# A change to a kernel

A Trainium2 kernel in raw Bass. Each change is traced through the code before it is run; then its result is given, and at the end why.

## The inputs

From the reference program:

~~~python
D_MODEL = 1024
BATCH = 1
SEQ = 256
DEPTH = 2
D_MIX = D_MODEL
CONV_CH = D_MIX // 2
SGU_CH = D_MIX - CONV_CH
CONV_GROUPS = 8
SGU_HEADS = 4
SGU_HEAD_DIM = SGU_CH // SGU_HEADS
CONV_WIDTH = 31
CHUNK = 128
D_IN = 2 * CONV_CH + 2 * SGU_CH
D_FF = 2816
N_EXPERTS = 8
TOP_K = 2
N_DENSE = (DEPTH + 1) // 2
N_MOE = DEPTH // 2
EPS = 1e-6
DEPTH_2 = 1
N_META = 16
BLOCK = 128
PAD = BLOCK - N_META
HEAD_DIM = 64
SB_HEADS = 8
SB_WIDTH = SB_HEADS * HEAD_DIM
SWA_Q_HEADS = 16
SWA_KV_HEADS = 2
SWA_GROUP = SWA_Q_HEADS // SWA_KV_HEADS
SWA_WIDTH = SWA_Q_HEADS * HEAD_DIM
SWA_KV_WIDTH = SWA_KV_HEADS * HEAD_DIM
WINDOW = 128
ROPE_THETA = 10000.0
RMS_EPS = 1e-6
SPLITS = (SB_WIDTH, SB_WIDTH, SB_WIDTH, SWA_WIDTH, SWA_KV_WIDTH, SWA_KV_WIDTH, SB_WIDTH, SWA_WIDTH, D_MODEL, D_MODEL)
IN_COLS = sum(SPLITS)
_drawn_inputs = setup_inputs
def setup_inputs(seed=0):
    out = dict(first_inputs(seed))
    for name, value in second_inputs(seed + 1).items():
        if name != "x":
            out[name + "_2"] = value
    return out
def setup_inputs(seed=0):
    import zlib
    import numpy as np
    out = dict(_drawn_inputs(seed))
    spreads = {}
    factors = {'conv_nb': 3.478,
     'sgu_nb': 3.863,
     'norm_gain_2': 7.977,
     'attn_sinks_2': 8.0,
     'final_norm_gain_2': 2.707}
    for name, (base, spread) in spreads.items():
        noise = np.random.default_rng([zlib.crc32(name.encode()), seed]).standard_normal(out[name].shape)
        drawn = base * np.exp(spread * noise) if base else spread * noise
        out[name] = __import__('jax').numpy.asarray(drawn.astype(out[name].dtype))
    for name, factor in factors.items():
        out[name] = (out[name] * factor).astype(out[name].dtype)
    return out
~~~

## The kernel

This version passes the check below. Parts that the changes do not touch are left out, as marked.

~~~python
import numpy as np
import concourse.bass as bass
from concourse import mybir
F32 = mybir.dt.float32
F32R = mybir.dt.float32r
BF16 = mybir.dt.bfloat16
I32 = mybir.dt.int32
ALU = mybir.AluOpType
ACT = mybir.ActivationFunctionType
AX = mybir.AxisListType
P = 128
T = 256
NB = T // P
D = 1024
KT = D // P
# ... lines 16 to 20 left out
FF = 2816
FT = FF // P
NE = 8
EPS = 1e-6
ITEMS = NE + (2 * T) // (P + 1)
NEG = -1e30
RAWS, SPLITS = 4, 3
RAWSB = 3
# ... lines 29 to 36 stand in the diff
BCH_IN, BCH_SB, BCH_SW, BCH_OUT = 20, 2, 4, 4
Q2W = 320
META = 16
HD = 64
# ... lines 41 to 44 left out
O_SBQ, O_SBK, O_SBV, O_SWQ = 0, 512, 1024, 1536
# ... lines 46 to 49 left out
def constants():
    i = np.arange(P)
    ident = np.eye(P)
    iota = np.tile(i[None, :], (P, 1))
    small = np.concatenate([ident, iota], 1)
# ... lines 55 to 63 left out
    mix = np.concatenate([causal, centre, mean8.reshape(P, -1), spread8.reshape(P, -1)], 1)
    before = (i[:, None] < i[None, :]).astype(float)
    e = np.arange(NE)
    earlier = np.tile((e[None, :] < e[:, None]).astype(float).reshape(1, -1), (P, 1))
    route = np.concatenate([before, np.ones((P, P)), earlier, np.tile(e[None, :], (P, 1))], 1)
# ... lines 69 to 74 left out
    half = HD // 2
    inv = np.float32(10000.0) ** (-np.arange(half, dtype=np.float32) / half)
    def angles(pos):
        a = pos.astype(np.float32)[:, None] * inv.astype(np.float32)[None, :]
        c, s = np.cos(a), np.sin(a)
        return np.concatenate([c, c], 1), np.concatenate([-s, s], 1)
    parts = [upto, -np.ones((P, P)), sbmask, np.concatenate([meta, own], 1), np.concatenate([prev, own], 1)]
# ... lines 82 to 89 stand in the diff
    def nbytes(shape, dt):
        return (int(np.prod(shape[1:])) * size[dt] + 31) // 32 * 32
    def place(name, shape, dt, cursor=None):
        cur = at if cursor is None else cursor
        t = nc.alloc_sbuf_tensor_at(name, list(shape), dt, offset=cur[0])
        cur[0] += nbytes(shape, dt)
        return t
    ring_at = at[0]
    raw = place("raw", [P, RAWS, SLOT], F32)
    high = place("high", [P, SPLITS, SLOT], F32R)
    low = place("low", [P, SPLITS, SLOT], F32R)
# ... lines 101 to 107 left out
    xT_hi = place("xT_hi", [P, KT, T], F32R)
    xT_lo = place("xT_lo", [P, KT, T], F32R)
    gain = place("gain", [P, D], F32)
    small = place("small", [P, 2 * P], F32)
    ident, iota = small[:, 0:P], small[:, P:2 * P]
    eps = place("eps", [P, 1], F32)
# ... lines 114 to 122 stand in the diff
    assert R0 + 56320 <= nc.sbuf_usable_end, (R0, nc.sbuf_usable_end)
    xn = nc.alloc_sbuf_tensor_at("xn", [P, NB, D], F32, offset=R0)
    cur = [R0 + 8192]
# ... lines 126 to 151 left out
    cur = [R0]
# ... lines 153 to 156 left out
    cur = [R0]
    eT_hi = place("eT_hi", [P, FT, P], F32R, cur)
    eT_lo = place("eT_lo", [P, FT, P], F32R, cur)
    eh = place("eh", [P, FF], F32, cur)
# ... lines 161 to 170 stand in the diff
    earlier = croute[:, 2 * P:2 * P + NE * NE].rearrange("p (a b) -> p a b", a=NE)
    number = croute[:, 2 * P + NE * NE:]
    router = place("router", [P, KT, NE], F32, cur)
    router_hi = place("router_hi", [P, KT, NE], F32R, cur)
    router_lo = place("router_lo", [P, KT, NE], F32R, cur)
    assert cur[0] <= nc.sbuf_usable_end
    cur = [R0 + 22528]
# ... lines 178 to 181 left out
    chosen = place("chosen", [P, NB, NE], F32, cur)
    top = place("top", [P, NB], F32, cur)
    share = place("share", [P, NB, NE], F32, cur)
    total = place("total", [P, NB], F32, cur)
    place_in = place("place_in", [P, NB, NE], F32, cur)
    crowd = place("crowd", [P, NE], F32, cur)
    crowds = place("crowds", [P, NE, NE], F32, cur)
# ... lines 189 to 195 stand in the diff
    mT_lo = place("mT_lo", [P, KT, P], F32R, spare)
    swqT_at = [spare[0] - 8192]
# ... lines 198 to 200 left out
    cur = [R0]
# ... lines 202 to 221 left out
    cur = [work]
# ... lines 223 to 237 left out
    cur = [gates_at]
# ... lines 239 to 243 left out
    ps = nc.alloc_psum_tensor("ps", [P, 8, 512], F32)
    TP = (4, 5)
    DOWN = (6, 7, 0, 1)
    def f(t):
        return t.bitcast(F32)
    def sem(name):
        return nc.alloc_semaphore(name)
    w_landed = [sem(f"w_landed{s}") for s in range(RAWS)]
    hi_made, lo_made, w_used = sem("hi_made"), sem("lo_made"), sem("w_used")
    wb_landed = [sem(f"wb_landed{s}") for s in range(RAWSB)]
# ... lines 254 to 260 stand in the diff
    sumsq_made = [sem(f"sumsq_made{b}") for b in range(NB)]
# ... lines 262 to 281 left out
    router_hi_made, router_lo_made = sem("router_hi_made"), sem("router_lo_made")
# ... lines 283 to 300 stand in the diff
    def mixer_source(l, j):
        if j < 8:
            q, kh = Z_ORDER[j // 2], j % 2
# ... lines 304 to 313 left out
    wg_v = a["moe_wg"].rearrange("l e (t p) n -> (l e) p t n", p=P)
    wu_v = a["moe_wu"].rearrange("l e (t p) n -> (l e) p t n", p=P)
# ... lines 316 to 325 stand in the diff
    def slot_view(ring, s, rows, width, kt=None):
        return ring[:, s, 0:rows * width].rearrange("p (t n) -> p t n", t=rows)
    def load(sp, c, src):
        if c >= RAWS:
            sp.wait_ge(lo_made, c - RAWS + 1)
        rows, width = src.shape[1], src.shape[2]
        sp.dma_start(slot_view(raw, c % RAWS, rows, width), src).then_inc(w_landed[c % RAWS], 16)
    def load_item(sp, i, j, src):
        sp.wait_ge(lo_made, chunk(i, j - RAWS + 1))
        rows, width = src.shape[1], src.shape[2]
# ... lines 336 to 360 left out
    def three(out, xh, xl, wh, wl, first, last):
        nc.tensor.matmul(out, xh, wh, start=first, stop=False)
        nc.tensor.matmul(out, xh, wl, start=False, stop=False)
        return nc.tensor.matmul(out, xl, wh, start=False, stop=last)
    def row_product(hT, lT, tiles, s, acc_of, blocks, first, last, rings=None, done=None):
        hr, lr = rings or (high, low)
        wh, wl = (slot_view(r, s, len(tiles), D) for r in (hr, lr))
# ... lines 368 to 380 left out
        for n, t in enumerate(tiles):
            for b in range(blocks):
# ... lines 383 to 393 stand in the diff
    xm_landed, meta_sum, meta_std, meta_made = sem("xm_landed"), sem("meta_sum"), sem("meta_std"), sem("meta_made")
# ... lines 395 to 414 left out
    META_TILES = {1: (192, 320, 0), 2: (0, 320, 128), 3: (0, 320, 448), 4: (0, 256, 768), 8: (0, 256, 1024)}
    META_ORDER = sorted(META_TILES)
    SBO, SWO = O_SBQ, O_SWQ
# ... lines 418 to 433 left out
    def second_loads(sp, n_items):
# ... lines 435 to 438 left out
        for c in range(BCH_IN + BCH_SB + BCH_SW + BCH_OUT):
# ... lines 440 to 448 left out
            sp.dma_start(slot_view(rawb, c % RAWSB, src.shape[1], src.shape[2]), src).then_inc(wb_landed[c % RAWSB], 16)
        for b in range(NB):
            sp.wait_ge(xn_made, 2 * NORMS - 1 + b)
# ... lines 452 to 460 stand in the diff
        pool.wait_ge(second_landed, 32)
        pool.tensor_copy(sbm[:, :], csec[:, 2 * P:3 * P]).then_inc(masks_made, 1)
        pool.tensor_copy(swm[:, :, :], csec[:, 3 * P:7 * P].rearrange("p (b n) -> p b n", b=NB)).then_inc(masks_made, 1)
        pool.tensor_copy(identb[:, :], ident).then_inc(masks_made, 1)
    def second_scalar(act, n_items, prepare, norm_std, xt_high):
        steps = [0]
        def step(ins):
            steps[0] += 1
            ins.then_inc(act_steps, 1)
            act.wait_ge(act_steps, steps[0])
        made = [0]
        def high_upto(c):
            while made[0] <= min(c, 29):
                c1 = made[0]
                act.wait_ge(wb_landed[c1 % RAWSB], 16 * (c1 // RAWSB + 1))
                if c1 >= SPLITS:
                    act.wait_ge(bw_used, c1 - SPLITS + 1)
                n = words_b(c1)
# ... lines 479 to 485 stand in the diff
        nc.scalar.activation(xm_junk[:, :], xm[:, :], ACT.Square, accum_out=meta_s[:, 0:1]).then_inc(meta_sum, 1)
        act.wait_ge(meta_sum, 1)
        nc.scalar.activation(meta_s[:, 1:2], meta_s[:, 0:1], ACT.Sqrt, bias=eps[0:META, 0:1], scale=1.0 / D).then_inc(meta_std, 1)
# ... lines 489 to 614 left out
    def second_vector(dve, n_items, step, norm_sum, norm_apply, xt_low):
        made = [0]
        def low_upto(c):
            while made[0] <= min(c, 29):
                c1 = made[0]
                dve.wait_ge(bhi_made, c1 + 1)
                n = words_b(c1)
# ... lines 622 to 628 stand in the diff
        dve.wait_ge(meta_std, 1)
        dve.wait_ge(gain_b_landed, 16)
        step(nc.vector.reciprocal(meta_s[:, 2:3], meta_s[:, 1:2]))
        nc.vector.scalar_tensor_tensor(xm[:, :], xm[:, :], meta_s[:, 2:3], gain_b[0:META, :], ALU.mult, ALU.mult).then_inc(meta_made, 1)
# ... lines 633 to 642 left out
        for q in range(9):
            low_upto(q + 2)
            if q in META_TILES:
                lo, hi, to = META_TILES[q]
# ... lines 647 to 651 left out
        half = HD // 2
# ... lines 653 to 1021 left out
    with nc.Block() as block:
        @block.sync
        def _(sp):
            for b in range(NB):
                sp.dma_start(x[:, b, :], a["x"][0, b * P:b * P + P, :]).then_inc(x_landed[b], 16)
            sp.dma_start(gain[:, :], a["norm_mix"][0:1, :].to_broadcast([P, D])).then_inc(gain_landed[0], 16)
            sp.dma_start(small[:, :], a["c_small"]).then_inc(small_landed, 16)
            c = 0
            for l in range(2):
                for j in range(MIX_CHUNKS):
                    load(sp, c, mixer_source(l, j))
                    c += 1
                if l == 0:
# ... lines 1035 to 1045 stand in the diff
            with sp.Fori(NE, ITEMS) as i:
# ... lines 1047 to 1052 stand in the diff
        def _(pool):
            def load_gain(n, src):
                pool.wait_ge(xn_made, 2 * n)
                pool.dma_start(gain[:, :], src.to_broadcast([P, D])).then_inc(gain_landed[1], 16)
            def load_mix(l):
                rows = rows16[:, :]
                pool.dma_start(cmix[:, :], a["c_mix"]).then_inc(mix_landed, 16)
                pool.dma_start(rows[0:4, :], a["sgu_b"][l]).then_inc(mix_landed, 16)
                for n, name in enumerate(("conv_b", "conv_ng", "conv_nb")):
                    pool.dma_start(rows[4 + 4 * n:8 + 4 * n, :], a[name][l].rearrange("(t p) -> t p", p=P)).then_inc(mix_landed, 16)
# ... lines 1063 to 1091 left out
            pool.wait_ge(mix_landed, 16 * 18)
            diagonals(1)
# ... lines 1094 to 1099 stand in the diff
        def _(act):
            made = [0]
# ... lines 1102 to 1217 left out
            for b in range(NB):
                nc.scalar.activation(xn_hi[:, b, :], xn[:, b, :], ACT.Copy).then_inc(xs_hi, 1)
# ... lines 1220 to 1276 stand in the diff
            made = [0]
# ... lines 1278 to 1282 left out
            def step(ins):
                steps[0] += 1
                ins.then_inc(dve_steps, 1)
                dve.wait_ge(dve_steps, steps[0])
# ... lines 1287 to 1323 left out
            def mixer(l):
# ... lines 1325 to 1341 left out
                def conv(first_tap, last_tap):
                    for k in range(first_tap, last_tap):
                        for n, t in enumerate(DVE_TILES, base + len(DVE_TILES) * k):
# ... lines 1345 to 1349 left out
                            else:
                                dve.wait_ge(conv_step, n - len(DVE_TILES) + 1)
                                ins = nc.vector.scalar_tensor_tensor(yT[:, t, :], src, w, yT[:, t, :], ALU.mult, ALU.add)
# ... lines 1353 to 1371 left out
                for b in range(NB):
                    dve.wait_ge(sp_filled, 2 * l + b + 1)
                    dve.wait_ge(u_made, 2 * l + b + 1)
                    for hh in range(SH):
                        part = u[:, b, hh * P:hh * P + P]
                        ins = nc.vector.scalar_tensor_tensor(part, ps[:, b, hh * P:hh * P + P], cols[:, hh:hh + 1], part,
# ... lines 1378 to 1393 left out
                for m in range(2):
                    dve.wait_ge(rb_filled, 2 * l + m + 1)
                    dve.wait_ge(yc_made, 2 * l + m + 1)
                    nc.vector.tensor_tensor(yT[:, 2 * m:2 * m + 2, :], yT[:, 2 * m:2 * m + 2, :],
                                            ps[:, 3 - m, :].rearrange("p (t n) -> p t n", t=2), ALU.mult).then_inc(yn_made, 1)
                for m in range(2):
                    dve.wait_ge(cat_hi, 4 * l + 3 + m)
                    nc.vector.tensor_tensor(xT_lo[:, 2 * m:2 * m + 2, :], sq[:, 2 * m:2 * m + 2, :],
# ... lines 1402 to 1407 stand in the diff
                dve.wait_ge(x_landed[b], 16)
                norm_apply(0, xn, b)
# ... lines 1410 to 1415 left out
            for j in range(FFN_CHUNKS):
                low_upto(c0 + min(j + 2, FFN_CHUNKS + 1))
                if j < 16 and j % 2 == 1:
                    q = j // 2
                    for b in range(NB):
                        dve.wait_ge(w_used, MIX_CHUNKS + 2 * q + 2)
                        dve.wait_ge(silu_made, 2 * q + b + 1)
                        part = h[:, b, (q % 4) * TW:(q % 4) * TW + TW]
# ... lines 1424 to 1450 left out
            nc.vector.tensor_scalar(chosen[:, :, :], rank[:, :, :], 1.5, None, ALU.is_lt).then_inc(chosen_made, 1)
# ... lines 1452 to 1456 left out
            step(nc.vector.tensor_tensor(share[:, :, :], share[:, :, :],
                                         total[:, :].rearrange("p (b o) -> p b o", o=1).to_broadcast([P, NB, NE]), ALU.mult))
            dve.wait_ge(places_ready, 1)
            step(nc.vector.scalar_tensor_tensor(place_in[:, :, :], ps[:, 1, 0:NB * NE].rearrange("p (b e) -> p b e", b=NB), 1.0,
# ... lines 1461 to 1554 stand in the diff
                item(i, low_item)
            dve.wait_ge(routed, 1)
            n_items = dve.value_load(plan[0:1, 3:4], min_val=NE - 1, max_val=ITEMS - 1) + 1
# ... lines 1558 to 1567 stand in the diff
            def norm_transposes(n, tn, b):
# ... lines 1569 to 1728 left out
            nc.tensor.matmul(ps[:, 1, NE:2 * NE], before, chosen[:, 1, :], start=True, stop=False)
            nc.tensor.matmul(ps[:, 1, NE:2 * NE], ones, chosen[:, 0, :], start=False, stop=True)
            nc.tensor.matmul(ps[:, 1, 2 * NE:3 * NE], ones, chosen[:, 0, :], start=True, stop=False)
# ... lines 1732 to 1804 stand in the diff
            pe.wait_ge(routed, 1)
            n_items = pe.value_load(plan[0:1, 3:4], min_val=NE - 1, max_val=ITEMS - 1) + 1
# ... lines 1807 to 1815 stand in the diff
        "meta_tokens_2", "norm_gain_2", "w_in_2", "w_branch_sb_2", "w_branch_swa_2", "w_out_2", "attn_sinks_2",
# ... lines 1817 to 1831 left out
~~~

## The check

Each version is built for the chip and then run in the instruction-level simulator with its race detector on. The run must end, and the outputs must be finite and agree with the reference within bounds. A version can fail by a data race, a semaphore race, a deadlock, NaN or inf, wrong values, a read of memory that it has not written, or a refusal by the build. The simulator fills memory that was never written with NaN and refuses most reads of bytes that still belong to an earlier tile. The race detector takes semaphore waits and drains, with what follows from them, as order. Queue order serves between TensorE's matmuls and transposes, except in the row-tile case below; on another engine it does not order a compute instruction's write after an earlier compute instruction's read, whatever the distance. It also counts as data races, when nothing orders them, two engines on one PSUM bank and 32-partition quadrant, reads included; two matmuls from different row tiles of one tiling mode into one bank and quadrant; and two Pool instructions in which different Q7 cores both read or both write the same 16 partitions, the cores being counted from each operand's start partition. A wait on an engine's compute instruction covers its earlier compute instructions. Most reads of SBUF or PSUM bytes last written under another tensor's name are refused, padding included.

## Change 1, to the kernel above

~~~diff
--- before.py
+++ after.py
@@ -29,8 +29,10 @@
 SLOT = 3072
 MIX_CHUNKS = 12
 FFN_CHUNKS = 24
-GW = 704
 TW = 352
+HALF = FF // 2
+HT = FT // 2
+PIECES = ((0, 512), (512, 1024), (1024, HALF))
 LAYER_CHUNKS = MIX_CHUNKS + FFN_CHUNKS
 MOE0 = LAYER_CHUNKS + MIX_CHUNKS
 SLOTB = 2560
@@ -82,8 +84,9 @@
     for pos in (META + i, META + P + i, i):
         parts += angles(pos)
     second = np.concatenate(parts, 1)
+    zero = np.zeros((1, D))
     return {k: np.ascontiguousarray(v, dtype=np.float32) for k, v in
-            dict(c_small=small, c_mix=mix, c_route=route, c_second=second).items()}
+            dict(c_small=small, c_mix=mix, c_route=route, c_second=second, c_zero=zero).items()}
 def model_program(nc, a, out):
     at = [((nc.sbuf_base + 63) // 64) * 64]
     size = {F32: 4, F32R: 4, I32: 4, BF16: 2}
@@ -114,9 +117,10 @@
     sumsq = place("sumsq", [P, NB], F32)
     std = place("std", [P, NB], F32)
     rstd = place("rstd", [P, NB], F32)
-    items = place("items", [P, ITEMS + 1, 4], F32)
-    now = place("now", [P, 2], F32)
-    gates_now = place("gates_now", [P, 2], F32)
+    row_of = place("row_of", [P, 2, NB], F32)
+    row_idx = place("row_idx", [P, 2, NB], I32)
+    row_gate = place("row_gate", [P, 2, NB], F32)
+    turn = place("turn", [P, 2], F32)
     unused = place("unused", [P, 24], F32)
     plan = place("plan", [P, 4], I32)
     R0 = at[0]
@@ -161,10 +165,19 @@
     xn_hi = place("xn_hi", [P, NB, D], F32R, cur)
     xn_lo = place("xn_lo", [P, NB, D], F32R, cur)
     pick = place("pick", [P, NB, P], F32R, cur)
-    drop = place("drop", [P, NB, P], F32R, cur)
     assert cur[0] <= nc.sbuf_usable_end, cur
-    xe_hi, eo_hi = (xT_hi[:, 4 * n:4 * n + 4, :].rearrange("p a b -> p (a b)") for n in range(2))
-    xe_lo, eo_lo = (xT_lo[:, 4 * n:4 * n + 4, :].rearrange("p a b -> p (a b)") for n in range(2))
+    xe_hi = xT_hi[:, 0:4, :].rearrange("p a b -> p (a b)")
+    xe_lo = xT_lo[:, 0:4, :].rearrange("p a b -> p (a b)")
+    cur = [R0 + 33792]
+    second_at = [cur[0]]
+    xg = place("xg", [P, D], F32, cur)
+    eo = place("eo", [P, D], F32, cur)
+    y_first = place("y_first", [P, NB, D], F32, cur)
+    y_second = place("y_second", [P, NB, D], F32, second_at)
+    assert cur[0] <= nc.sbuf_usable_end, cur
+    xs = nc.dram_tensor("xs", ((ITEMS + 1) * P, D), F32, kind="Internal").ap()
+    ys = nc.dram_tensor("ys", (ITEMS * P, D), F32, kind="Internal").ap()
+    xs_v, ys_v = (t.rearrange("(i p) n -> i p n", p=P) for t in (xs, ys))
     cur = [nc.sbuf_usable_end // 32 * 32 - 2112]
     croute = place("croute", [P, 2 * P + NE * NE + NE], F32, cur)
     before, ones = croute[:, 0:P], croute[:, P:2 * P]
@@ -189,7 +202,11 @@
     crowd_at = place("crowd_at", [P, NE], F32, cur)
     which = place("which", [P, 3, NE], F32, cur)
     planf = place("planf", [P, 4], F32, cur)
-    dots = place("dots", [P, 3, 5, NE], F32, cur)
+    dots = place("dots", [P, 3, NE], F32, cur)
+    over = place("over", [P, NB, NE], F32, cur)
+    shift = place("shift", [P, NE], F32, cur)
+    dest = place("dest", [P, NB, NE], F32, cur)
+    same = place("same", [P, NB, NE], F32, cur)
     assert cur[0] <= R0 + 22528 + 11264, cur
     meta_kv = place("meta_kv", [P, 1280], F32, spare)
     mT_hi = place("mT_hi", [P, KT, P], F32R, spare)
@@ -254,7 +271,7 @@
     bhi_made, blo_made, bw_used = sem("bhi_made"), sem("blo_made"), sem("bw_used")
     x_landed = [sem(f"x_landed{b}") for b in range(NB)]
     gain_landed = [sem("gain0_landed"), sem("gain_landed")]
-    region_free = sem("region_free")
+    region_free, pool_steps = sem("region_free"), sem("pool_steps")
     small_landed, gain_b_landed = sem("small_landed"), sem("gain_b_landed")
     mix_landed, route_landed, second_landed = sem("mix_landed"), sem("route_landed"), sem("second_landed")
     eps_made = sem("eps_made")
@@ -283,18 +300,27 @@
     logits_ready, logit_made, expo_made = sem("logits_ready"), sem("logit_made"), sem("expo_made")
     chosen_made, places_ready, routed = sem("chosen_made"), sem("places_ready"), sem("routed")
     xs_hi, xs_lo = sem("xs_hi"), sem("xs_lo")
-    now_made, pick_made = sem("now_made"), sem("pick_made")
+    pick_made, rows_made = sem("pick_made"), sem("rows_made")
+    g0_filled, g0_hi, g0_freed = sem("g0_filled"), sem("g0_hi"), sem("g0_freed")
+    xs_zero, ys_zero, xs_landed, xg_landed = sem("xs_zero"), sem("ys_zero"), sem("xs_landed"), sem("xg_landed")
+    eo_made, eo_landed, moe_added = sem("eo_made"), sem("eo_landed"), sem("moe_added")
+    y_landed = [[sem(f"y_landed{r}{b}") for b in range(NB)] for r in range(2)]
     tp_filled, tp_hi, tp_freed = sem("tp_filled"), sem("tp_hi"), sem("tp_freed")
     esilu_made, emult_made = sem("esilu_made"), sem("emult_made")
-    eo_hi_made, eo_lo_made = sem("eo_hi_made"), sem("eo_lo_made")
     Z_ORDER = (1, 0, 3, 2)
     DVE_TILES = (0, 1, 3)
     PE_TILE = 2
     OUT_ROWS = (4, 6, 0, 2)
     def down_tiles(d):
         return range(3 * d, min(3 * d + 3, FT))
+    def half_tiles(d):
+        first = HT * (d // 4) + 3 * (d % 4)
+        return range(first, min(first + 3, HT * (d // 4 + 1)))
     def words(c):
-        j = (c - MOE0) % FFN_CHUNKS if c >= MOE0 else c % LAYER_CHUNKS - MIX_CHUNKS
+        if c >= MOE0:
+            j = (c - MOE0) % FFN_CHUNKS
+            return 2 * HALF if j < 16 else D * len(half_tiles(j - 16))
+        j = c % LAYER_CHUNKS - MIX_CHUNKS
         if j < 0:
             return 2048
         return 8 * TW if j < 16 else D * len(down_tiles(j - 16))
@@ -316,10 +342,11 @@
     wd_v = a["moe_wd"].rearrange("l e (t p) n -> (l e) p t n", p=P)
     def expert_source(e, j):
         if j < 16:
-            g, kh = j // 4, j % 2
-            w = wg_v if j % 4 < 2 else wu_v
-            return w[e, :, 4 * kh:4 * kh + 4, g * GW:g * GW + GW]
-        t = down_tiles(j - 16)
+            g, k = j // 4, 2 * (j % 4)
+            w = wg_v if g % 2 == 0 else wu_v
+            first = HALF * (g // 2)
+            return w[e, :, k:k + 2, first:first + HALF]
+        t = half_tiles(j - 16)
         return wd_v[e, :, t[0]:t[-1] + 1, :]
     def chunk(i, j):
         return MOE0 + FFN_CHUNKS * i + j
@@ -383,11 +410,12 @@
                 mm = products(n, t, b)
         return mm
     BATCHES = ((0, 4), (4, 8), (8, 11), (11, 15), (15, 19), (19, 22))
-    BATCH_GROUPS = (1, 2, 2, 3, 4, 4)
-    GATHER_AFTER = {19: (0, 1), 21: (2, 3)}
-    AFTER_T = {6: 0, 9: 1, 10: 2, 13: 3, 17: 4, 18: 5}
+    BATCH_BANKS = (6, 7, 6, 0, 1, 0)
+    FILLS = 8
+    X_AFTER = {20: (0, 1), 21: (1, 0)}
+    AFTER_T = {9: 0, 10: 1, 11: 2, 17: 3, 18: 4, 19: 5}
     def fill_no(i, pos):
-        return 16 * i + pos
+        return FILLS * i + pos
     def batch_of(tile):
         return next(n for n, (lo, hi) in enumerate(BATCHES) if lo <= tile < hi)
     NORMS = 7
@@ -452,9 +480,9 @@
             sp.dma_start(out[0, b * P:b * P + P, :], xn[:, b, :]).then_inc(out_written, 16)
         sp.wait_ge(out_written, 32)
     def second_small_loads(pool):
-        pool.wait_ge(region_free, 1)
         pool.memset(f(mT_hi[:, :, :]), 0.0).then_inc(mt_zero, 1)
         pool.memset(f(mT_lo[:, :, :]), 0.0).then_inc(mt_zero, 1)
+        pool.wait_ge(region_free, 1)
         pool.memset(sbkTm[:, :, :, :], 0.0).then_inc(mt_zero, 1)
         pool.dma_start(csec[:, :], a["c_second"]).then_inc(second_landed, 16)
         pool.dma_start(sinks[:, :], a["attn_sinks_2"][0:1, :].to_broadcast([P, SWH])).then_inc(second_landed, 16)
@@ -479,7 +507,7 @@
                 nc.scalar.activation(highb[:, c1 % SPLITS, 0:n], rawb[:, c1 % RAWSB, 0:n], ACT.Copy).then_inc(bhi_made, 1)
                 made[0] += 1
         prepare(ACT.Sqrt)
-        act.wait_ge(tp_freed, fill_no(n_items, 4))
+        act.wait_ge(moe_added, 3)
         norm_std(4, 0)
         norm_std(4, 1)
         act.wait_ge(xm_landed, 16)
@@ -622,7 +650,7 @@
                 nc.vector.tensor_tensor(lowb[:, c1 % SPLITS, 0:n], rawb[:, c1 % RAWSB, 0:n], f(highb[:, c1 % SPLITS, 0:n]),
                                         ALU.subtract).then_inc(blo_made, 1)
                 made[0] += 1
-        dve.wait_ge(tp_freed, fill_no(n_items, 4))
+        dve.wait_ge(moe_added, 4)
         norm_sum(4)
         norm_apply(4, x, 0)
         norm_apply(4, x, 1)
@@ -1035,11 +1063,27 @@
                     for j in range(FFN_CHUNKS):
                         load(sp, c, ffn_source(j))
                         c += 1
+                        if 4 <= j < 16:
+                            zero = a["c_zero"][0:1, :].to_broadcast([P, D])
+                            sp.dma_start(xs_v[j - 4, :, :], zero).then_inc(xs_zero, 16)
+                            if j < 15:
+                                sp.dma_start(ys_v[j - 4, :, :], zero).then_inc(ys_zero, 16)
+            def load_tokens(i):
+                if isinstance(i, int):
+                    sp.wait_ge(xs_landed, 16 * 2 * NB)
+                    sp.wait_ge(g0_filled, 4)
+                else:
+                    sp.wait_ge(tp_filled, fill_no(i, 0))
+                sp.dma_start(xg[:, :], xs_v[i + 1, :, :]).then_inc(xg_landed, 16)
             for j in range(FFN_CHUNKS):
+                if j == 12:
+                    load_tokens(0)
                 load(sp, c, expert_source(0, j))
                 c += 1
             with sp.Fori(1, NE) as i:
                 for j in range(FFN_CHUNKS):
+                    if j == 12:
+                        load_tokens(i)
                     load_item(sp, i, j, expert_source(i, j))
             sp.wait_ge(routed, 1)
             n_items = sp.value_load(plan[0:1, 3:4], min_val=NE - 1, max_val=ITEMS - 1) + 1
@@ -1047,6 +1091,8 @@
                 with sp.If(i < n_items):
                     e = sp.value_load(plan[0:1, bass.ds(i - NE, 1)], min_val=0, max_val=NE - 1)
                     for j in range(FFN_CHUNKS):
+                        if j == 12:
+                            load_tokens(i)
                         load_item(sp, i, j, expert_source(e, j))
             second_loads(sp, n_items)
         @block.gpsimd
@@ -1094,6 +1140,25 @@
             sgu_gain(1)
             load_gain(3, a["norm_ffn"][1:2, :])
             load_gain(4, a["norm_final"].rearrange("(o d) -> o d", o=1))
+            pool.wait_ge(rows_made, 1)
+            pool.wait_ge(xs_zero, 16 * (ITEMS + 1))
+            for r in range(2):
+                for b in range(NB):
+                    pool.indirect_dma_start(xs, bass.IndirectOffsetOnAxis(row_idx[:, r, b:b + 1], 0), xn[:, b, :],
+                                            None).then_inc(xs_landed, 16)
+            pool.wait_ge(routed, 1)
+            n_items = pool.value_load(plan[0:1, 3:4], min_val=NE - 1, max_val=ITEMS - 1) + 1
+            for r, y in enumerate((y_first, y_second)):
+                pool.wait_ge(eo_landed, 16 * (n_items + r))
+                if r == 0:
+                    pool.wait_ge(g0_filled, 4)
+                else:
+                    pool.wait_ge(tp_filled, fill_no(n_items, 0))
+                pool.tensor_tensor(turn[:, r:r + 1], eps[:, :], eps[:, :], ALU.add).then_inc(pool_steps, 1)
+                pool.wait_ge(pool_steps, r + 1)
+                for b in range(NB):
+                    pool.indirect_dma_start(y[:, b, :], None, ys,
+                                            bass.IndirectOffsetOnAxis(row_idx[:, r, b:b + 1], 0)).then_inc(y_landed[r][b], 16)
             second_small_loads(pool)
             load_gain(5, a["final_norm_gain_2"].rearrange("(o d) -> o d", o=1))
         @block.scalar
@@ -1220,57 +1285,65 @@
             prepare(ACT.Exp)
             act.wait_ge(logit_made, 1)
             nc.scalar.activation(share[:, :, :], share[:, :, :], ACT.Exp).then_inc(expo_made, 1)
-            def gathered_high(fill, p):
-                act.wait_ge(tp_filled, fill + 1)
-                nc.scalar.activation(xe_hi[:, p * 2 * P:(p + 1) * 2 * P], ps[:, TP[p % 2], 0:2 * P], ACT.Copy).then_inc(tp_hi, 1)
-            def item(i, mh, finish):
+            def item(i, mh):
                 first = isinstance(i, int)
                 if not first:
                     mh(i, 0)
                     mh(i, 1)
-                if not first:
                     finish(i)
                 mh(i, 2)
                 for j in range(3, FFN_CHUNKS + 2):
                     if j < FFN_CHUNKS:
                         mh(i, j)
                     c = j - 2
-                    if c < 16 and c % 4 == 1:
-                        g = c // 4
+                    if c in (3, 11):
+                        half = c // 8
                         act.wait_ge(w_used, chunk(i, c) + 1)
-                        if first and g == 0:
+                        if first and half == 0:
                             act.wait_ge(routed, 1)
-                        for t in range(2):
-                            nc.scalar.activation(eh[:, g * GW + t * TW:g * GW + t * TW + TW], ps[:, t, 0:TW],
+                        for t, (lo, hi) in enumerate(PIECES):
+                            nc.scalar.activation(eh[:, half * HALF + lo:half * HALF + hi], ps[:, t, 0:hi - lo],
                                                  ACT.Silu).then_inc(esilu_made, 1)
                     if c in AFTER_T:
                         n = AFTER_T[c]
                         lo, hi = BATCHES[n]
-                        act.wait_ge(tp_filled, fill_no(i, 6 + n) + 1)
+                        act.wait_ge(tp_filled, fill_no(i, n) + 1)
+                        if first and n == 0:
+                            act.wait_ge(xs_landed, 16 * 2 * NB)
                         nc.scalar.activation(eT_hi[:, lo:hi, :].rearrange("p t n -> p (t n)"),
-                                             ps[:, TP[n % 2], 0:(hi - lo) * P], ACT.Copy).then_inc(tp_hi, 1)
-                    for p in GATHER_AFTER.get(c, ()):
-                        gathered_high(fill_no(i, 12 + p), p)
-            def finish(i):
+                                             ps[:, BATCH_BANKS[n], 0:(hi - lo) * P], ACT.Copy).then_inc(tp_hi, 1)
+                    if c in X_AFTER:
+                        part, bank = X_AFTER[c]
+                        act.wait_ge(tp_filled, fill_no(i, 6 + part) + 1)
+                        nc.scalar.activation(xe_hi[:, part * 4 * P:(part + 1) * 4 * P], ps[:, bank, :], ACT.Copy).then_inc(tp_hi, 1)
+            def finish(i, last=False):
                 act.wait_ge(w_used, chunk(i, 0))
+                act.wait_ge(eo_landed, 16 * i)
+                if last:
+                    for b in range(NB):
+                        act.wait_ge(y_landed[0][b], 16)
                 for half in range(2):
-                    nc.scalar.activation(eo_hi[:, half * 512:half * 512 + 512], ps[:, 6 + half, :], ACT.Copy).then_inc(eo_hi_made, 1)
+                    nc.scalar.activation(eo[:, half * 512:half * 512 + 512], ps[:, 6 + half, :], ACT.Copy).then_inc(eo_made, 1)
+                act.wait_ge(eo_made, 2 * i)
+                act.dma_start(ys_v[i - 1, :, :], eo[:, :]).then_inc(eo_landed, 16)
             def static_high(i, j):
                 if chunk(0, j) >= made[0]:
                     high_upto(chunk(0, j))
             def high_item(i, j):
                 make_high_item(act, i, j)
+            act.wait_ge(ys_zero, 16 * ITEMS)
             for p in range(4):
-                gathered_high(p, p)
-            item(0, static_high, finish)
+                act.wait_ge(g0_filled, p + 1)
+                nc.scalar.activation(xe_hi[:, p * 2 * P:(p + 1) * 2 * P], ps[:, TP[p % 2], 0:2 * P], ACT.Copy).then_inc(g0_hi, 1)
+            item(0, static_high)
             with act.Fori(1, NE) as i:
-                item(i, high_item, finish)
+                item(i, high_item)
             act.wait_ge(routed, 1)
             n_items = act.value_load(plan[0:1, 3:4], min_val=NE - 1, max_val=ITEMS - 1) + 1
             with act.Fori(NE, ITEMS) as i:
                 with act.If(i < n_items):
-                    item(i, high_item, finish)
-            finish(n_items)
+                    item(i, high_item)
+            finish(n_items, last=True)
             second_scalar(act, n_items, prepare, norm_std, xt_high)
         @block.vector
         def _(dve):
@@ -1402,6 +1475,7 @@
                                             f(xT_hi[:, 2 * m:2 * m + 2, :]), ALU.subtract).then_inc(cat_lo, 1)
                 low_upto(c0 + MIX_CHUNKS)
             nc.vector.memset(eps[:, :], EPS).then_inc(eps_made, 1)
+            nc.vector.memset(row_of[:, :, :], 0.0).then_inc(eo_landed, 16)
             dve.wait_ge(x_landed[1], 16)
             norm_sum(0)
             for b in range(NB):
@@ -1461,94 +1535,75 @@
                                                 chosen[:, :, :], ALU.add, ALU.mult))
             step(nc.vector.tensor_scalar(place_in[:, :, :], place_in[:, :, :], -1.0, None, ALU.add))
             step(nc.vector.tensor_scalar(crowd[:, :], ps[:, 1, NB * NE:(NB + 1) * NE], P + 0.5, None, ALU.is_gt))
-            for b in range(NB):
-                step(nc.vector.tensor_copy(items[:, 0:NE, b], place_in[:, b, :]))
-                step(nc.vector.tensor_copy(items[:, 0:NE, 2 + b], share[:, b, :]))
-            def add_scattered(pos, half):
-                for b in range(NB):
-                    part = x[:, b, half * 512:half * 512 + 512]
-                    dve.wait_ge(tp_filled, pos + b + 1)
-                    nc.vector.scalar_tensor_tensor(part, ps[:, TP[b], :], gates_now[:, b:b + 1], part, ALU.mult,
-                                                   ALU.add).then_inc(tp_freed, 1)
-            def finish(i):
-                for half in range(2):
-                    dve.wait_ge(eo_hi_made, 2 * i + half - 1)
-                    nc.vector.tensor_tensor(eo_lo[:, half * 512:half * 512 + 512], ps[:, 6 + half, :],
-                                            f(eo_hi[:, half * 512:half * 512 + 512]), ALU.subtract).then_inc(eo_lo_made, 1)
-            def select(i):
-                row = items[:, i:i + 1, :] if isinstance(i, int) else items[:, bass.ds(i, 1), :]
-                nc.vector.tensor_copy(now[:, :], row[:, 0, 0:2]).then_inc(now_made, 1)
-                dve.wait_ge(now_made, 2 * i + 1)
-                for b in range(NB):
-                    nc.vector.tensor_scalar(pick[:, b, :], iota, now[:, b:b + 1], None, ALU.is_equal).then_inc(pick_made, 1)
-            def gathered_low(i, p):
-                dve.wait_ge(tp_hi, 10 * i + p + 1)
-                nc.vector.tensor_copy(xe_lo[:, p * 2 * P:(p + 1) * 2 * P], ps[:, TP[p % 2], 2 * P:4 * P]).then_inc(tp_freed, 1)
             def item(i, ml):
                 first = isinstance(i, int)
-                row = items[:, i:i + 1, :] if first else items[:, bass.ds(i, 1), :]
                 ml(i, 0)
                 ml(i, 1)
-                if not first:
-                    finish(i)
                 ml(i, 2)
                 for j in range(3, FFN_CHUNKS + 2):
                     if j < FFN_CHUNKS:
                         ml(i, j)
                     c = j - 2
-                    if c < 16 and c % 4 == 3:
-                        g = c // 4
+                    if c in (7, 15):
+                        half = c // 8
                         dve.wait_ge(w_used, chunk(i, c) + 1)
-                        for t in range(2):
-                            dve.wait_ge(esilu_made, 8 * i + 2 * g + t + 1)
-                            part = eh[:, g * GW + t * TW:g * GW + t * TW + TW]
-                            nc.vector.tensor_tensor(part, part, ps[:, 2 + t, 0:TW], ALU.mult).then_inc(emult_made, 1)
-                    if c == 3 and not first:
-                        add_scattered(fill_no(i, 0), 0)
-                    if c == 4 and not first:
-                        add_scattered(fill_no(i, 2), 1)
-                    if c == 4:
-                        if not first:
-                            dve.wait_ge(tp_freed, fill_no(i, 3) + 1)
-                        nc.vector.tensor_copy(gates_now[:, :], row[:, 0, 2:4]).then_inc(now_made, 1)
-                        dve.wait_ge(now_made, 2 * i + 2)
-                    if c == 5:
-                        for b in range(NB):
-                            dve.wait_ge(tp_filled, fill_no(i, 4 + b) + 1)
-                            nc.vector.tensor_copy(drop[:, b, :], ps[:, TP[b], 0:P]).then_inc(tp_freed, 1)
+                        for t, (lo, hi) in enumerate(PIECES):
+                            dve.wait_ge(esilu_made, 6 * i + 3 * half + t + 1)
+                            part = eh[:, half * HALF + lo:half * HALF + hi]
+                            nc.vector.tensor_tensor(part, part, ps[:, 3 + t, 0:hi - lo], ALU.mult).then_inc(emult_made, 1)
                     if c in AFTER_T:
                         n = AFTER_T[c]
                         lo, hi = BATCHES[n]
-                        dve.wait_ge(tp_hi, 10 * i + 4 + n + 1)
-                        nc.vector.tensor_tensor(eT_lo[:, lo:hi, :].rearrange("p t n -> p (t n)"), ps[:, TP[n % 2], 0:(hi - lo) * P],
+                        dve.wait_ge(tp_hi, fill_no(i, n) + 1)
+                        nc.vector.tensor_tensor(eT_lo[:, lo:hi, :].rearrange("p t n -> p (t n)"),
+                                                ps[:, BATCH_BANKS[n], 0:(hi - lo) * P],
                                                 f(eT_hi[:, lo:hi, :]).rearrange("p t n -> p (t n)"),
                                                 ALU.subtract).then_inc(tp_freed, 1)
-                    if c == 16:
-                        select(i + 1)
-                    for p in GATHER_AFTER.get(c, ()):
-                        gathered_low(i + 1, p)
+                    if c in X_AFTER:
+                        part, bank = X_AFTER[c]
+                        dve.wait_ge(tp_hi, fill_no(i, 6 + part) + 1)
+                        words = slice(part * 4 * P, (part + 1) * 4 * P)
+                        nc.vector.tensor_tensor(xe_lo[:, words], ps[:, bank, :], f(xe_hi[:, words]), ALU.subtract).then_inc(tp_freed, 1)
             def static_low(i, j):
                 if chunk(0, j) >= made[0]:
                     low_upto(chunk(0, j))
             def low_item(i, j):
                 make_low_item(dve, i, j)
-            select(0)
+            for b in range(NB):
+                nc.vector.tensor_scalar(pick[:, b, :], iota, place_in[:, b, 0:1], None, ALU.is_equal).then_inc(pick_made, 1)
             for p in range(4):
-                gathered_low(0, p)
+                dve.wait_ge(g0_hi, p + 1)
+                nc.vector.tensor_copy(xe_lo[:, p * 2 * P:(p + 1) * 2 * P], ps[:, TP[p % 2], 2 * P:4 * P]).then_inc(g0_freed, 1)
+            def experts(row):
+                return row.rearrange("p (o e) -> p o e", o=1).to_broadcast([P, NB, NE])
+            def tokens(column):
+                return column.rearrange("p (b o) -> p b o", o=1).to_broadcast([P, NB, NE])
             step(nc.vector.tensor_tensor(crowds[:, :, :], crowd[:, :].rearrange("p (o e) -> p o e", o=1).to_broadcast([P, NE, NE]),
                                          earlier, ALU.mult))
             step(nc.vector.tensor_reduce(crowd_at[:, :], crowds[:, :, :], AX.X, ALU.add))
+            step(nc.vector.tensor_tensor(shift[:, :], crowd_at[:, :], number, ALU.subtract))
+            step(nc.vector.tensor_scalar(shift[:, :], shift[:, :], float(P), float(P * (NE - 1)), ALU.mult, ALU.add))
+            step(nc.vector.tensor_scalar(over[:, :, :], place_in[:, :, :], P - 0.5, None, ALU.is_gt))
+            step(nc.vector.tensor_tensor(dest[:, :, :], over[:, :, :], experts(shift[:, :]), ALU.mult))
+            step(nc.vector.tensor_tensor(dest[:, :, :], dest[:, :, :], place_in[:, :, :], ALU.add))
+            step(nc.vector.tensor_scalar(shift[:, :], number, float(P), 1.0, ALU.mult, ALU.add))
+            step(nc.vector.tensor_tensor(dest[:, :, :], dest[:, :, :], experts(shift[:, :]), ALU.add))
+            step(nc.vector.tensor_tensor(dest[:, :, :], dest[:, :, :], chosen[:, :, :], ALU.mult))
+            step(nc.vector.tensor_reduce(row_of[:, 1, :], dest[:, :, :], AX.X, ALU.max))
+            step(nc.vector.tensor_reduce(row_of[:, 0, :], dest[:, :, :], AX.X, ALU.add))
+            step(nc.vector.tensor_tensor(row_of[:, 0, :], row_of[:, 0, :], row_of[:, 1, :], ALU.subtract))
+            for r in range(2):
+                step(nc.vector.tensor_tensor(same[:, :, :], dest[:, :, :], tokens(row_of[:, r, :]), ALU.is_equal))
+                step(nc.vector.tensor_tensor(same[:, :, :], same[:, :, :], share[:, :, :], ALU.mult))
+                step(nc.vector.tensor_reduce(row_gate[:, r, :], same[:, :, :], AX.X, ALU.add))
+            step(nc.vector.tensor_scalar(row_of[:, :, :], row_of[:, :, :], -1.0, None, ALU.add))
+            nc.vector.tensor_copy(row_idx[:, :, :], row_of[:, :, :]).then_inc(rows_made, 1)
             for k in range(ITEMS - NE):
                 step(nc.vector.scalar_tensor_tensor(which[:, k, :], crowd_at[:, :], float(k), crowd[:, :], ALU.is_equal, ALU.mult))
-                for n, row in enumerate((place_in[:, 0, :], place_in[:, 1, :], share[:, 0, :], share[:, 1, :])):
-                    step(nc.vector.tensor_tensor_reduce(out=dots[:, k, n, :], in0=which[:, k, :], in1=row, scale=1.0, scalar=0.0,
-                                                        op0=ALU.mult, op1=ALU.add, accum_out=items[:, NE + k, n:n + 1]))
-                step(nc.vector.tensor_tensor_reduce(out=dots[:, k, 4, :], in0=which[:, k, :], in1=number, scale=1.0, scalar=0.0,
+                step(nc.vector.tensor_tensor_reduce(out=dots[:, k, :], in0=which[:, k, :], in1=number, scale=1.0, scalar=0.0,
                                                     op0=ALU.mult, op1=ALU.add, accum_out=planf[:, k:k + 1]))
-            step(nc.vector.tensor_scalar(items[:, NE:ITEMS, 0:NB], items[:, NE:ITEMS, 0:NB], -float(P), None, ALU.add))
             step(nc.vector.tensor_reduce(planf[:, 3:4], crowd[:, :], AX.X, ALU.add))
             step(nc.vector.tensor_scalar(planf[:, 3:4], planf[:, 3:4], float(NE - 1), None, ALU.add))
-            step(nc.vector.memset(items[:, ITEMS, :], -1.0))
             nc.vector.tensor_copy(plan[:, :], planf[:, :]).then_inc(routed, 1)
             item(0, static_low)
             with dve.Fori(1, NE) as i:
@@ -1558,10 +1613,13 @@
             with dve.Fori(NE, ITEMS) as i:
                 with dve.If(i < n_items):
                     item(i, low_item)
-            finish(n_items)
+            for r, y in enumerate((y_first, y_second)):
+                for b in range(NB):
+                    dve.wait_ge(y_landed[r][b], 16)
+                    nc.vector.scalar_tensor_tensor(x[:, b, :], y[:, b, :], row_gate[:, r, b:b + 1], x[:, b, :], ALU.mult,
+                                                   ALU.add).then_inc(moe_added, 1)
+                dve.wait_ge(moe_added, NB * (r + 1))
             nc.vector.memset(one[:, :], 1.0).then_inc(region_free, 1)
-            add_scattered(fill_no(n_items, 0), 0)
-            add_scattered(fill_no(n_items, 2), 1)
             second_vector(dve, n_items, step, norm_sum, norm_apply, xt_low)
         @block.tensor
         def _(pe):
@@ -1732,73 +1790,72 @@
             nc.tensor.matmul(ps[:, 1, 2 * NE:3 * NE], ones, chosen[:, 1, :], start=False, stop=True).then_inc(places_ready, 1)
             keep_warm(3, 36)
             pe.wait_ge(xs_lo, 2)
-            def scatter(first_fill, half):
-                c = slice(half * 512, half * 512 + 512)
-                for b in range(NB):
-                    pe.wait_ge(tp_freed, first_fill + b - 1)
-                    nc.tensor.matmul(ps[:, TP[b], :], drop[:, b, :], eo_hi[:, c], start=True, stop=False)
-                    nc.tensor.matmul(ps[:, TP[b], :], drop[:, b, :], eo_lo[:, c], start=False, stop=True).then_inc(tp_filled, 1)
-            def gather(fill, p):
-                if not isinstance(fill, int) or fill >= 2:
-                    pe.wait_ge(tp_freed, fill - 1)
+            def gather(p):
+                if p >= 2:
+                    pe.wait_ge(g0_freed, p - 1)
                 for part, base in ((xn_hi, 0), (xn_lo, 2 * P)):
                     for kk in range(2):
                         k = 2 * p + kk
                         for b in range(NB):
                             mm = nc.tensor.matmul(ps[:, TP[p % 2], base + kk * P:base + kk * P + P],
                                                   part[:, b, k * P:k * P + P], pick[:, b, :], start=(b == 0), stop=(b == 1))
+                mm.then_inc(g0_filled, 1)
+            def token_tiles(i, part, bank):
+                pe.wait_ge(xg_landed, 16 * (i + 1))
+                pe.wait_ge(tp_freed, fill_no(i, 5 + part))
+                for kk in range(4):
+                    k = 4 * part + kk
+                    mm = nc.tensor.transpose(ps[:, bank, kk * P:kk * P + P], xg[:, k * P:k * P + P], ident)
                 mm.then_inc(tp_filled, 1)
             def item(i):
                 first = isinstance(i, int)
                 for j in range(16):
-                    g, up, kh = j // 4, j % 4 // 2, j % 2
+                    g, up, half = j // 4, j // 4 % 2, j // 8
                     pe.wait_ge(lo_made, chunk(i, j) + 1)
                     if j == 0:
-                        pe.wait_ge(tp_freed, 4 if first else fill_no(i, 0))
-                    if kh == 0 and not (first and g == 0):
-                        pe.wait_ge(emult_made if up else esilu_made, 8 * i + 2 * g)
-                    wh, wl = (slot_view(r, j % SPLITS, 4, GW) for r in (high, low))
-                    for k in range(4):
-                        kt = 4 * kh + k
-                        for t in range(2):
-                            c = slice(t * TW, t * TW + TW)
-                            mm = three(ps[:, 2 * up + t, 0:TW], xe_hi[:, kt * P:kt * P + P], xe_lo[:, kt * P:kt * P + P],
-                                       wh[:, k, c], wl[:, k, c], kt == 0, kt == KT - 1)
+                        if first:
+                            pe.wait_ge(g0_freed, 4)
+                        else:
+                            pe.wait_ge(tp_freed, fill_no(i, 0))
+                    if j == 4 and not first:
+                        pe.wait_ge(emult_made, 6 * i)
+                    if j == 8:
+                        pe.wait_ge(esilu_made, 6 * i + 3)
+                    if j == 12:
+                        pe.wait_ge(emult_made, 6 * i + 3)
+                    wh, wl = (slot_view(r, j % SPLITS, 2, HALF) for r in (high, low))
+                    for k in range(2):
+                        kt = 2 * (j % 4) + k
+                        for t, (lo, hi) in enumerate(PIECES):
+                            mm = three(ps[:, 3 * up + t, 0:hi - lo], xe_hi[:, kt * P:kt * P + P], xe_lo[:, kt * P:kt * P + P],
+                                       wh[:, k, lo:hi], wl[:, k, lo:hi], kt == 0, kt == KT - 1)
                     mm.then_inc(w_used, 1)
-                    if j == 3 and not first:
-                        pe.wait_ge(eo_lo_made, 2 * i)
-                        scatter(fill_no(i, 0), 0)
-                    if j == 4 and not first:
-                        scatter(fill_no(i, 2), 1)
-                    if j == 5:
-                        for b in range(NB):
-                            pe.wait_ge(tp_freed, fill_no(i, 4 + b) - 1)
-                            nc.tensor.transpose(ps[:, TP[b], 0:P], f(pick[:, b, :]), ident).then_inc(tp_filled, 1)
                     hidden_transposes(i, j)
                 for d in range(8):
                     j = 16 + d
-                    tiles = down_tiles(d)
+                    tiles = half_tiles(d)
                     pe.wait_ge(lo_made, chunk(i, j) + 1)
-                    pe.wait_ge(tp_freed, fill_no(i, 6 + batch_of(tiles[-1])) + 1)
+                    pe.wait_ge(tp_freed, fill_no(i, max(batch_of(tiles[-1]), 2)) + 1)
                     row_product(eT_hi, eT_lo, tiles, j % SPLITS, lambda b, half: 6 + half, 1, d == 0,
                                 d == 7).then_inc(w_used, 1)
                     hidden_transposes(i, j)
-                    if j in GATHER_AFTER:
-                        pe.wait_ge(pick_made, 2 * i + 4)
-                        for p in GATHER_AFTER[j]:
-                            gather(fill_no(i, 12 + p), p)
+                    if j in X_AFTER:
+                        token_tiles(i, *X_AFTER[j])
             def hidden_transposes(i, j):
                 if j in AFTER_T:
                     n = AFTER_T[j]
                     lo, hi = BATCHES[n]
-                    pe.wait_ge(emult_made, 8 * i + 2 * BATCH_GROUPS[n])
-                    pe.wait_ge(tp_freed, fill_no(i, 6 + n) - 1)
+                    pe.wait_ge(emult_made, 6 * i + n + 1)
+                    if n < 2 and not isinstance(i, int):
+                        pe.wait_ge(eo_made, 2 * i)
+                    if n in (2, 5):
+                        pe.wait_ge(tp_freed, fill_no(i, n) - 1)
                     for t in range(lo, hi):
-                        mm = nc.tensor.transpose(ps[:, TP[n % 2], (t - lo) * P:(t - lo + 1) * P], eh[:, t * P:t * P + P], ident)
+                        mm = nc.tensor.transpose(ps[:, BATCH_BANKS[n], (t - lo) * P:(t - lo + 1) * P], eh[:, t * P:t * P + P], ident)
                     mm.then_inc(tp_filled, 1)
             pe.wait_ge(pick_made, 2)
             for p in range(4):
-                gather(p, p)
+                gather(p)
             item(0)
             with pe.Fori(1, NE) as i:
                 item(i)
@@ -1807,9 +1864,6 @@
             with pe.Fori(NE, ITEMS) as i:
                 with pe.If(i < n_items):
                     item(i)
-            pe.wait_ge(eo_lo_made, 2 * n_items)
-            scatter(fill_no(n_items, 0), 0)
-            scatter(fill_no(n_items, 2), 1)
             second_tensor(pe, n_items, norm_transposes)
 _INS = ["x", "norm_mix", "w_in", "conv_w", "conv_b", "conv_ng", "conv_nb", "sgu_ng", "sgu_nb", "sgu_w", "sgu_b", "w_out",
         "norm_ffn", "ffn_wg", "ffn_wu", "ffn_wd", "moe_router", "moe_wg", "moe_wu", "moe_wd", "norm_final",
~~~

### Trace

1. The diff, in order.
- Constants: GW goes; HALF=1408, HT=11 and PIECES (512, 512, 384) arrive; `c_zero` is a new constant.
- Placement: `items`, `now`, `gates_now` and `drop` go. `row_of`, `row_idx`, `row_gate`, `turn`, `xg`, `eo`, `y_first` and `y_second` come, with DRAM `xs` (12 blocks) and `ys` (11 blocks).
- Routing scratch: `dots` shrinks; `over`, `shift`, `dest` and `same` are added.
- Semaphores: g0_*, xs_*, ys_zero, xg_landed, eo_*, y_landed, moe_added, pool_steps.
- Chunks: `words`, `expert_source`, `half_tiles`; batches use banks 6,7,6,0,1,0; 8 fills per item.
- Pool: scatter, two gathers, mT memsets moved ahead of `region_free`.
- SP: zero DMAs, `load_tokens`. ACT, DVE and PE: item bodies rewritten, `finish` writes `ys`, tail adds y to x.

2. Space. eT_hi, eT_lo and eh take 3 x 11264 = 33792, so `xg` starts at R0+33792, `eo` at +37888, `y_first` at +41984, ending at 50176. That is below the asserted 56320. `y_second` takes 8192 bytes from 33792, exactly `xg` plus `eo`. The persistent pieces removed (192+32+32) exceed those added (4 x 32). In the routing area `dots` falls from 480 to 96 bytes and 224 are added. Space closes.

3. Chunk shapes. Gate/up: `w[e, :, k:k + 2, ...]` is 2 x 1408 = 2816 words, within SLOT 3072. Down: half_tiles gives 0-2, 3-5, 6-8, 9-10, 11-13, 14-16, 17-19, 20-21, at most 3072 words. `words` matches. Each piece is at most 512 fp32, one bank.

4. Row numbers. For a chosen pair, place p: dest = p + 128e + 1. If p >= 128, `shift` adds 128(crowd_at - e) + 896, giving p - 128 + 128(8 + crowd_at) + 1. The final `-1.0` makes it zero-based. Unchosen entries become 0, so max is the later row and sum minus max the earlier. All values are under 2^24, hence exact. `same` picks the gate before the subtraction. Block i of `xs` is item i, and ITEMS = 8 + 512//129 = 11, so rows stay in bounds; `xs_v[i + 1]` at i=10 reads block 11, which exists and is zeroed (j=4..15, 12 trips).

5. Can an `xs` or `ys` row be read unwritten? Pool waits `xs_zero` 192 before scattering; SP waits `xs_landed` 64 before the first read. ACT waits `ys_zero` 176 before writing. Every gathered `ys` row lies in an item that was run. Closed.

6. Do the four scatters, issued back to back, write one another's rows? The Trainium skill's DMA page says DMAs on one queue are not ordered and that indices within one DMA must be unique. Each (token, expert) pair has its own row by step 4, so the bytes are disjoint. Only a detector that charges each scatter with all of `xs` would object; nothing printed says it does. A residual risk.

7. PSUM, item i. Gate uses banks 0-2, up 3-5. PE j=4 waits `emult_made` 6i, j=8 `esilu_made` 6i+3, j=12 `emult_made` 6i+3; each covers the preceding readers. Batch 0 goes to bank 6 at j=9 after `eo_made` 2i, batch 1 to bank 7 likewise, batch 2 to bank 6 after tp_freed 8i+1. Down d=0 waits fill index max(0,2)+1, so 8i+3: batches 0-2 are out of banks 6 and 7. Batch 3 (bank 0) waits `emult_made` 6i+4, which follows silu 6i+4, the reader of bank 0. Batch 4 (bank 1) waits 6i+5. Batch 5 (bank 0) waits tp_freed 8i+4, batch 3 freed. Token part 0 (bank 1) waits 8i+5, part 1 (bank 0) waits 8i+6. The next j=0 waits 8(i+1). Every reuse is ordered.

8. First item: banks 4 and 5 held the pick gather; `pe.wait_ge(g0_freed, 4)` closes those. The DVE readers of bank 1 (`place_in`, `crowd`) precede the g0_freed increments on DVE and are stepped. Closed.

9. Does an item stall? PE j=9 needs emult 6i+1, made by DVE in loop j=9 (c=7) after low chunk 9; that needs w_used of chunk 7 and silu from c=3. PE j=20 needs batch 3 (c=17, loop 19) for its matmul and batch 4 (c=18, loop 20) for its token tiles. j=21 needs batch 4 for the matmul and batch 5 (c=19, loop 21) for the tiles. ACT converts chunk j before c=j-2, needing chunk j landed (`w_landed`) and w_used of j-3. In item 0 SP stops at j=12 for `xs_landed`, which needs `rows_made` and `xs_zero`; DVE emits `rows_made` before item(0), and Pool's preceding `load_gain(4)` needs xn_made 8, met by norms 0-3. No cycle.

10. Overlays. `xg` covers xn_hi: SP waits `g0_filled` 4, after PE's reads. The first eT_hi write covers `xn`, the scatter source: `act.wait_ge(xs_landed, 16 * 2 * NB)` orders it. eh covers routing scratch: `routed`, last of the DVE chain, is waited. Later `xg` loads wait tp_filled 8i, all earlier token transposes. The token copies into xe_hi follow that item's matmuls through tp_filled. `xg`, `eo` and the y tiles are all read under the name that wrote them.

11. eo_landed. `nc.vector.memset(row_of...).then_inc(eo_landed, 16)` primes 16. finish(1) waits 16, then DMAs to 32; finish(i) waits 16i and leaves 16(i+1). At most one DMA is in flight on it, so a partial count cannot satisfy a later wait. The Trainium skill's DMA page asks for a dedicated semaphore that is 0 at its first DMA use; this one is 16. That is a hazard of convention; the counts themselves are unambiguous, and no refusal is visible in the printed code.

12. Tail. Pool r=0 waits 16*n_items: items 0..n_items-2 are in `ys`. Could an earlier row lie in the last item? A token's two rows are in different items, since experts differ, so the smaller is never in the last. finish(n_items) waits `y_landed[0]`, then writes the last block; this also orders it against the first gather. r=1 waits 16*(n_items+1) and tp_filled 8*n_items, so `xg` and `eo` are free. No cycle: r=0 does not need the last write. `y_first` covers xn_lo; `g0_filled` 4 is waited.

13. The adds: x += y*gate, each round followed by `dve.wait_ge(moe_added, NB * (r + 1))`. ACT's wait for 3 and DVE's for 4 replace the old tp_freed waits. `region_free` follows all four adds, so later users of the region are safe.

14. The mT memsets now precede `region_free`. The definition of `spare` is left out. Pool has by then waited for the last `eo` write, which follows every expert matmul, and for all fills. What else sits there cannot be shown; no printed line conflicts.

15. The `turn` adds are Pool SBUF operations on fp32; `eps` was written by DVE long before `rows_made`. Legal.

16. Weighing: no certain fault was found. The riskiest new access is the second gather into `y_second` over `xg` and `eo`, closed by `pool.wait_ge(eo_landed, 16 * (n_items + r))` with the tp_filled wait. What is left: detector treatment of the four scatters, the primed DMA semaphore, and the unseen `spare`. The forecast is a pass.

Verdict before the run: it passes the check (chance of passing: 69 in 100).

### Result

The version passed the check. It also gave the right result on a Trainium2 chip.

## Why change 1 passed

A near version failed with a semaphore race:

~~~text
SemaphoreRace: DVE (I-3597) waits for semaphore $196 y_landed >= 16, which can be met by Pool (I-920) (incremented it to 16) and also by Pool (I-923) (incremented it to 32): on hardware the wait may pass after either.
~~~

From that version to this one (the hunks that bear on the fault; 4 others are left out):

~~~diff
--- before.py
+++ after.py
@@ -302,6 +303,7 @@
     pick_made, rows_made = sem("pick_made"), sem("rows_made")
     g0_filled, g0_hi, g0_freed = sem("g0_filled"), sem("g0_hi"), sem("g0_freed")
-    xs_zero, xs_landed, xg_landed = sem("xs_zero"), sem("xs_landed"), sem("xg_landed")
-    eo_made, eo_landed, y_landed, moe_added = sem("eo_made"), sem("eo_landed"), sem("y_landed"), sem("moe_added")
+    xs_zero, ys_zero, xs_landed, xg_landed = sem("xs_zero"), sem("ys_zero"), sem("xs_landed"), sem("xg_landed")
+    eo_made, eo_landed, moe_added = sem("eo_made"), sem("eo_landed"), sem("moe_added")
+    y_landed = [[sem(f"y_landed{r}{b}") for b in range(NB)] for r in range(2)]
     tp_filled, tp_hi, tp_freed = sem("tp_filled"), sem("tp_hi"), sem("tp_freed")
     esilu_made, emult_made = sem("esilu_made"), sem("emult_made")
@@ -1152,9 +1155,9 @@
                 else:
                     pool.wait_ge(tp_filled, fill_no(n_items, 0))
-                pool.memset(unused[:, 22 + r:23 + r], 0.0).then_inc(pool_steps, 1)
+                pool.tensor_tensor(turn[:, r:r + 1], eps[:, :], eps[:, :], ALU.add).then_inc(pool_steps, 1)
                 pool.wait_ge(pool_steps, r + 1)
                 for b in range(NB):
                     pool.indirect_dma_start(y[:, b, :], None, ys,
-                                            bass.IndirectOffsetOnAxis(row_idx[:, r, b:b + 1], 0)).then_inc(y_landed, 16)
+                                            bass.IndirectOffsetOnAxis(row_idx[:, r, b:b + 1], 0)).then_inc(y_landed[r][b], 16)
             second_small_loads(pool)
             load_gain(5, a["final_norm_gain_2"].rearrange("(o d) -> o d", o=1))
@@ -1318,5 +1321,6 @@
                 act.wait_ge(eo_landed, 16 * i)
                 if last:
-                    act.wait_ge(y_landed, 16 * NB)
+                    for b in range(NB):
+                        act.wait_ge(y_landed[0][b], 16)
                 for half in range(2):
                     nc.scalar.activation(eo[:, half * 512:half * 512 + 512], ps[:, 6 + half, :], ACT.Copy).then_inc(eo_made, 1)
@@ -1611,5 +1616,5 @@
             for r, y in enumerate((y_first, y_second)):
                 for b in range(NB):
-                    dve.wait_ge(y_landed, 16 * (NB * r + b + 1))
+                    dve.wait_ge(y_landed[r][b], 16)
                     nc.vector.scalar_tensor_tensor(x[:, b, :], y[:, b, :], row_gate[:, r, b:b + 1], x[:, b, :], ALU.mult,
                                                    ALU.add).then_inc(moe_added, 1)
~~~

The place most easily broken is the return of expert rows. Pool issues two gathers per round, b = 0 and 1, with no wait between them, and DVE consumes each separately. This version gives every gather its own semaphore, `y_landed = [[sem(f"y_landed{r}{b}") ...`, and DVE takes `dve.wait_ge(y_landed[r][b], 16)` before reading `y[:, b, :]`. Only one DMA raises each, so 16 means that this gather has landed.

The near version let all four gathers increment one `y_landed` and waited on `16 * (NB * r + b + 1)`, so 16 for the first. The message names that wait and two increments, Pool I-920 to 16 and I-923 to 32: by those counts the two gathers of round 0. Either could finish first, and if the second did, DVE could add `y[:, 0, :]` before it had landed.

The rule is in the message and in the Trainium skill's DMA page: DMAs complete in no fixed order, and two in flight on one semaphore can mix their counts; it advises one semaphore per in-flight slot. ACT's old wait for `16 * NB` = 32 was not ambiguous: round 1 is issued only after `eo_landed` reaches `16 * (n_items + 1)`, which follows ACT's wait.

The trace in hindsight. Steps 12 and 13 decided it, but only in part: they used `y_landed[0]` and the adds without asking whether one gather's increment could satisfy another's wait, although step 11 asked exactly that of `eo_landed`. The trace's named riskiest access, the gather over `xg` and `eo`, is really closed by its waits. The pass settles for the checker the four scatters of step 6, the primed semaphore of step 11 (16 before its first DMA, against the DMA page's advice) and step 14's `spare`, which rested on left-out lines. The chip run gave the right result with the same code; it does not show that the advice on a zero start can be ignored elsewhere.

To carry over. When a change issues several DMAs without waits between them and consumes each result separately, check that each wait's semaphore can be raised only by its own DMA, that the wait is for the full count of all of them, or that each increment the wait does not count is ordered after the wait or after the increments it counts.
